# Attention half of the mixer's output projection moved to split F32R matmuls, with its operands placed in reused mixer buffers

A Trainium2 kernel in raw Bass, reviewed for correctness before it was run.

## The reference

~~~python
import math
import jax, jax.numpy as jnp
from jax import lax
import numpy as np
D_MODEL = 1024
BATCH = 1
SEQ = 256
DEPTH = 2
D_MIX = D_MODEL
D_ATTN = D_MIX // 2
D_CONV = D_MIX - D_ATTN
N_HEADS = 4
QK_NOPE = 128
QK_ROPE = 64
V_HEAD = D_ATTN // N_HEADS
Q_LORA = 256
KV_LORA = 128
CONV_WIDTH = 3
D_IN = Q_LORA + KV_LORA + QK_ROPE + 3 * D_CONV
ROPE_BASE = 10000.0
Q_BLOCK = 128
D_FF = 2816
N_EXPERTS = 8
TOP_K = 2
D_FF_EXPERT = 3584
N_DENSE = (DEPTH + 1) // 2
N_MOE = DEPTH // 2
RMS_EPS = 1e-6
LN_EPS = 1e-5
DEEPNORM_ALPHA = (2 * DEPTH) ** 0.25
DEEPNORM_BETA = (8 * DEPTH) ** -0.25
ADA_INIT_SCALE = 0.1
kernel_name = "hybrid_mla_shortconv_moe_deepnorm_adaln"
def rms_norm(x, g):
    xf = x.astype(jnp.float32)
    y = xf * lax.rsqrt(jnp.mean(xf * xf, axis=-1, keepdims=True) + RMS_EPS)
    return (y * g.astype(jnp.float32)).astype(x.dtype)
def layer_norm(x, g, b):
    xf = x.astype(jnp.float32)
    mu = jnp.mean(xf, axis=-1, keepdims=True)
    var = jnp.mean(jnp.square(xf - mu), axis=-1, keepdims=True)
    y = (xf - mu) * lax.rsqrt(var + LN_EPS) * g.astype(jnp.float32) + b.astype(jnp.float32)
    return y.astype(x.dtype)
def rope_angles(positions):
    inv_freq = ROPE_BASE ** (-jnp.arange(0, QK_ROPE, 2, dtype=jnp.float32) / QK_ROPE)
    ang = positions.astype(jnp.float32)[..., None] * inv_freq
    return jnp.cos(ang), jnp.sin(ang)
def apply_rope(x, cos, sin):
    half = x.shape[-1] // 2
    x1 = x[..., :half].astype(jnp.float32)
    x2 = x[..., half:].astype(jnp.float32)
    y = jnp.concatenate([x1 * cos - x2 * sin, x2 * cos + x1 * sin], axis=-1)
    return y.astype(x.dtype)
def causal_mla_attention(q_nope, q_rope, k_nope, k_rope, v):
    b, s, h, _ = q_nope.shape
    nb = s // Q_BLOCK
    scale = (QK_NOPE + QK_ROPE) ** -0.5
    qn = q_nope.reshape(b, nb, Q_BLOCK, h, QK_NOPE).transpose(1, 0, 2, 3, 4)
    qr = q_rope.reshape(b, nb, Q_BLOCK, h, QK_ROPE).transpose(1, 0, 2, 3, 4)
    key_pos = jnp.arange(s)
    def one_block(args):
        qn_b, qr_b, i = args
        sc = (jnp.einsum('bqhd,bkhd->bhqk', qn_b, k_nope)
              + jnp.einsum('bqhr,bkr->bhqk', qr_b, k_rope)).astype(jnp.float32) * scale
        q_pos = i * Q_BLOCK + jnp.arange(Q_BLOCK)
        mask = key_pos[None, :] <= q_pos[:, None]
        sc = jnp.where(mask[None, None], sc, jnp.finfo(jnp.float32).min)
        p = jax.nn.softmax(sc, axis=-1).astype(v.dtype)
        return jnp.einsum('bhqk,bkhd->bqhd', p, v)
    out = lax.map(one_block, (qn, qr, jnp.arange(nb)))
    return out.transpose(1, 0, 2, 3, 4).reshape(b, s, h * V_HEAD)
def causal_short_conv(u, w):
    s = u.shape[1]
    up = jnp.pad(u, ((0, 0), (CONV_WIDTH - 1, 0), (0, 0)))
    return sum(w[j] * up[:, j:j + s] for j in range(CONV_WIDTH))
def hybrid_mixer(h, cos, sin, w_in, q_norm_g, kv_norm_g, w_uq, w_ukv, conv_w, mix_norm_g, w_o):
    b, s, _ = h.shape
    z = h @ w_in
    o1 = Q_LORA
    o2 = o1 + KV_LORA
    o3 = o2 + QK_ROPE
    o4 = o3 + D_CONV
    o5 = o4 + D_CONV
    c_q, c_kv, k_rope = z[..., :o1], z[..., o1:o2], z[..., o2:o3]
    gate_b, gate_c, u = z[..., o3:o4], z[..., o4:o5], z[..., o5:]
    q = (rms_norm(c_q, q_norm_g) @ w_uq).reshape(b, s, N_HEADS, QK_NOPE + QK_ROPE)
    kv = (rms_norm(c_kv, kv_norm_g) @ w_ukv).reshape(b, s, N_HEADS, QK_NOPE + V_HEAD)
    q_nope, q_rope = q[..., :QK_NOPE], q[..., QK_NOPE:]
    k_nope, v = kv[..., :QK_NOPE], kv[..., QK_NOPE:]
    q_rope = apply_rope(q_rope, cos[:, :, None, :], sin[:, :, None, :])
    k_rope = apply_rope(k_rope, cos, sin)
    attn = causal_mla_attention(q_nope, q_rope, k_nope, k_rope, v)
    conv = gate_b * causal_short_conv(gate_c * u, conv_w)
    y = jnp.concatenate([rms_norm(attn, mix_norm_g[:D_ATTN]),
                         rms_norm(conv, mix_norm_g[D_ATTN:])], axis=-1)
    return y @ w_o
def swiglu(h, wg, wu, wd):
    return (jax.nn.silu(h @ wg) * (h @ wu)) @ wd
def top2_moe(h, router_w, router_b, wg, wu, wd):
    b, s, d = h.shape
    t = h.reshape(b * s, d)
    logits = (t @ router_w).astype(jnp.float32) + router_b.astype(jnp.float32)
    top_v, top_i = lax.top_k(logits, TOP_K)
    gates = jax.nn.softmax(top_v, axis=-1)
    combine = jnp.sum(jax.nn.one_hot(top_i, N_EXPERTS, dtype=jnp.float32) * gates[..., None], axis=1)
    combine = combine.astype(h.dtype)
    out = jnp.zeros_like(t)
    for e in range(N_EXPERTS):
        out = out + combine[:, e:e + 1] * swiglu(t, wg[e], wu[e], wd[e])
    return out.reshape(b, s, d)
def setup_inputs(seed: int = 0) -> dict:
    key = jax.random.key(seed)
    ks = iter(jax.random.split(key, 32))
    nrm = lambda shape, std: jax.random.normal(next(ks), shape, jnp.float32) * std
    gain = lambda shape: 1.0 + nrm(shape, 0.01)
    L = DEPTH
    x = nrm((BATCH, SEQ, D_MODEL), 1.0)
    c = nrm((BATCH, D_MODEL), 1.0)
    positions = (jnp.arange(SEQ, dtype=jnp.int32)[None, :]
                 + jax.random.randint(next(ks), (BATCH, 1), 0, 1024, dtype=jnp.int32))
    b_ada = nrm((L, 6, D_MODEL), 0.01)
    b_ada = b_ada.at[:, 2].add(1.0).at[:, 5].add(1.0).reshape(L, 6 * D_MODEL)
    return {
        "x": x,
        "c": c,
        "positions": positions,
        "w_in": nrm((L, D_MODEL, D_IN), D_MODEL ** -0.5),
        "q_norm_g": gain((L, Q_LORA)),
        "kv_norm_g": gain((L, KV_LORA)),
        "w_uq": nrm((L, Q_LORA, N_HEADS * (QK_NOPE + QK_ROPE)), Q_LORA ** -0.5),
        "w_ukv": nrm((L, KV_LORA, N_HEADS * (QK_NOPE + V_HEAD)), KV_LORA ** -0.5),
        "conv_w": nrm((L, CONV_WIDTH, D_CONV), CONV_WIDTH ** -0.5),
        "mix_norm_g": gain((L, D_MIX)),
        "w_o": nrm((L, D_MIX, D_MODEL), D_MIX ** -0.5 * DEEPNORM_BETA),
        "w_ada": nrm((L, D_MODEL, 6 * D_MODEL), D_MODEL ** -0.5 * ADA_INIT_SCALE),
        "b_ada": b_ada,
        "ln1_g": gain((L, D_MODEL)),
        "ln1_b": nrm((L, D_MODEL), 0.01),
        "ln2_g": gain((L, D_MODEL)),
        "ln2_b": nrm((L, D_MODEL), 0.01),
        "ffn_w_gate": nrm((N_DENSE, D_MODEL, D_FF), D_MODEL ** -0.5),
        "ffn_w_up": nrm((N_DENSE, D_MODEL, D_FF), D_MODEL ** -0.5),
        "ffn_w_down": nrm((N_DENSE, D_FF, D_MODEL), D_FF ** -0.5 * DEEPNORM_BETA),
        "moe_router_w": nrm((N_MOE, D_MODEL, N_EXPERTS), D_MODEL ** -0.5),
        "moe_router_b": nrm((N_MOE, N_EXPERTS), 0.01),
        "moe_w_gate": nrm((N_MOE, N_EXPERTS, D_MODEL, D_FF_EXPERT), D_MODEL ** -0.5),
        "moe_w_up": nrm((N_MOE, N_EXPERTS, D_MODEL, D_FF_EXPERT), D_MODEL ** -0.5),
        "moe_w_down": nrm((N_MOE, N_EXPERTS, D_FF_EXPERT, D_MODEL), D_FF_EXPERT ** -0.5 * DEEPNORM_BETA),
    }
def reference(x, c, positions, w_in, q_norm_g, kv_norm_g, w_uq, w_ukv, conv_w, mix_norm_g, w_o,
              w_ada, b_ada, ln1_g, ln1_b, ln2_g, ln2_b, ffn_w_gate, ffn_w_up, ffn_w_down,
              moe_router_w, moe_router_b, moe_w_gate, moe_w_up, moe_w_down):
    cos, sin = rope_angles(positions)
    c_act = jax.nn.silu(c)
    for l in range(DEPTH):
        mod = (c_act @ w_ada[l] + b_ada[l])[:, None, :]
        shift1, scale1, gate1, shift2, scale2, gate2 = jnp.split(mod, 6, axis=-1)
        h = x * (1 + scale1) + shift1
        y = hybrid_mixer(h, cos, sin, w_in[l], q_norm_g[l], kv_norm_g[l], w_uq[l], w_ukv[l],
                         conv_w[l], mix_norm_g[l], w_o[l])
        x = layer_norm(DEEPNORM_ALPHA * x + gate1 * y, ln1_g[l], ln1_b[l])
        h = x * (1 + scale2) + shift2
        if l % 2 == 0:
            i = l // 2
            f = swiglu(h, ffn_w_gate[i], ffn_w_up[i], ffn_w_down[i])
        else:
            i = l // 2
            f = top2_moe(h, moe_router_w[i], moe_router_b[i], moe_w_gate[i], moe_w_up[i], moe_w_down[i])
        x = layer_norm(DEEPNORM_ALPHA * x + gate2 * f, ln2_g[l], ln2_b[l])
    return x
_drawn_inputs = setup_inputs
def setup_inputs(seed=0):
    import zlib
    import numpy as np
    out = dict(_drawn_inputs(seed))
    spreads = {}
    factors = {'q_norm_g': 6.894,
     'kv_norm_g': 8.0,
     'mix_norm_g': 8.0,
     'ln1_g': 2.713,
     'ln2_g': 3.415,
     'moe_router_b': 31.567,
     'ln2_b': 2.863}
    for name, (base, spread) in spreads.items():
        noise = np.random.default_rng([zlib.crc32(name.encode()), seed]).standard_normal(out[name].shape)
        drawn = base * np.exp(spread * noise) if base else spread * noise
        out[name] = __import__('jax').numpy.asarray(drawn.astype(out[name].dtype))
    for name, factor in factors.items():
        out[name] = (out[name] * factor).astype(out[name].dtype)
    return out
~~~

## The kernel before

This version passed the check below.

Parts that the change does not touch are left out, as marked.

~~~python
from contextlib import ExitStack
import numpy as np
import concourse.bass as bass
from concourse import mybir
F32 = mybir.dt.float32
F32R = mybir.dt.float32r
I32 = mybir.dt.int32
ALU = mybir.AluOpType
ACT = mybir.ActivationFunctionType
AX_X = mybir.AxisListType.X
P = 128
D = 1024
KC = D // P
T = 256
TT = T // P
L = 2
HEADS, NOPE, ROPE, VH = 4, 128, 64, 128
HALF = ROPE // 2
Q_LORA, KV_LORA = 256, 128
ZA = Q_LORA + KV_LORA + ROPE
D_CONV = 512
CC = D_CONV // P
FF = 2816
FF_STEPS = FF // 256
E = 8
FE = 3584
E_STEPS = FE // 512
OVER = 3
ITEMS = E + OVER
SCALE = float(NOPE + ROPE) ** -0.5
ALPHA = float((2 * L) ** 0.25)
RMS_EPS, LN_EPS = 1e-6, 1e-5
MASKED = -1e30
ROPE_BASE = 10000.0
TWO_PI = 2.0 * np.pi
RING = 7
SLOT = 4096
RING_PAD = 224
HALF_PAD = 128
MIX_PAD = 40
UNIT = 1024
SRING = 4
HEAD = 4
SCATTER_BANKS = ((5, 6), (7, 2))
GATE_BANKS = (0, 7)
FF_UNITS = 6 * (FF_STEPS - 1) + 2
E_UNITS = 12 * E_STEPS
E_LOADS = 3 * E_STEPS
SMALL = (("q_norm_g", Q_LORA // P), ("kv_norm_g", KV_LORA // P), ("mix_norm_g", KC), ("conv_w", 3 * CC),
         ("ln1_g", KC), ("ln1_b", KC), ("ln2_g", KC), ("ln2_b", KC))
PRM_AT = {name: L * sum(rows for _, rows in SMALL[:n]) for n, (name, _) in enumerate(SMALL)}
PRM = L * sum(rows for _, rows in SMALL)
PRM_LOADS = len(SMALL)
VECS = 6
GATES = (2, 5)
BANK7 = [("ada", 0, 0, 0), "params", ("ada", 0, 1, 0)]
PE_ROWS = (1, 2, 3)
# ... lines 58 to 61 left out
ADA_ORDER = [("ada", l, n) for l in range(L) for n in range(2 * VECS)]
FF_ADA = [("ada", 0, 10), ("ada", 0, 11)] + [("ada", 1, n) for n in range(FF_STEPS - 2)]
EARLY = 4
MIX_UNITS = 12
MRING = 3
MIX_ADA = (((5, 6), (7,), (8, 9)), ((), (9, 10), (11,)))
# ... lines 68 to 80 left out
def trunk(nc, a, out):
    with ExitStack() as ctx:
        def sb(name, shape, dt=F32, stack=ctx):
            return stack.enter_context(nc.sbuf_tensor(name, shape, dt))
        sems = {}
        def sem(name):
            sems[name] = ctx.enter_context(nc.semaphore(name))
            return sems[name]
        ps = ctx.enter_context(nc.psum_tensor("ps", [P, 8, 512], F32))
        sb("ring_pad", [P, RING_PAD])
        ring = ExitStack()
        raw = [sb(f"raw{k}", [P, SLOT], stack=ring) for k in range(RING)]
        ring.close()
        low = [sb(f"low{k}", [P, SLOT], F32R) for k in range(RING)]
        x_sb = sb("x_sb", [P, TT, D])
        yv = sb("yv", [P, TT, D])
        h_t = sb("h_t", [P, KC, T])
        ln_g = sb("ln_g", [P, D])
        ln_b = sb("ln_b", [P, D])
        gate1 = sb("gate1", [P, D])
        front = ExitStack()
        gate2 = sb("gate2", [P, D], stack=front)
        front.close()
        hx_hi0 = sb("hx_hi0", [P, KC // 2, T], F32R)
        ada_acc = sb("ada_acc", [P, 2, D])
        ada_bias = sb("ada_bias", [P, D])
        att_tmp = sb("att_tmp", [P, D], stack=front)
        front.close()
        hx_hi1 = sb("hx_hi1", [P, KC // 2, T], F32R)
        hx_lo0 = sb("hx_lo0", [P, KC // 2, T], F32R)
        ident = sb("ident", [P, P])
        c_col = sb("c_col", [P, KC])
# ... lines 113 to 171 left out
        xn_rows = nc.dram_tensor("xn_rows", [T, D], F32, kind="Internal").ap()
        sb("mix_pad", [P, MIX_PAD])
        mix = ExitStack()
        zn = sb("zn", [P, TT, Q_LORA + KV_LORA], stack=mix)
        kr = sb("kr", [P, TT, 2, 2, ROPE], stack=mix)
        cq_t = sb("cq_t", [P, 2, T], stack=mix)
        ckv_t = sb("ckv_t", [P, T], stack=mix)
        kr_t = sb("kr_t", [P, 2, T], stack=mix)
        qr = sb("qr", [P, TT, HEADS, ROPE], stack=mix)
        qr_t = sb("qr_t", [P, 2, T], stack=mix)
        late = ExitStack()
        qn_t = sb("qn_t", [P, HEADS, T], stack=late)
        kn_t = sb("kn_t", [P, HEADS, T], stack=late)
        v_sb = sb("v_sb", [P, TT, HEADS * VH], stack=late)
        late.close()
        w_mix = sb("w_mix", [P, MRING, UNIT], F32R, mix)
        gb_t = sb("gb_t", [P, CC, T], stack=mix)
        gc_t = sb("gc_t", [P, CC, T], stack=mix)
        cv = sb("cv", [P, CC, T], stack=late)
        late.close()
        hx_lo1 = sb("hx_lo1", [P, KC // 2, T], F32R, mix)
        cu = sb("cu", [P, CC, T + 2], stack=mix)
        mix.close()
        hx_hi, hx_lo = (hx_hi0, hx_hi1), (hx_lo0, hx_lo1)
        rp_k = cu[:, 0, 2:].rearrange("p (k t r) -> p k t r", k=4, t=TT)
        rp_q = cv[:, :, :].rearrange("p k (t h r) -> p k t h r", t=TT, h=HEADS)
        p0 = zn[:, :, :].rearrange("p t n -> p (t n)")[:, 0:HEADS * P].rearrange("p (h s) -> p h s", h=HEADS)
        p1, cv_t, a_t = gb_t, gc_t, cv
        p_t0, p_t1 = qn_t, kn_t[:, :, 0:P]
        sq = h_t[:, 0:CC, :]
        ff = ExitStack()
        sb("half_pad", [P, HALF_PAD], stack=ff)
        w_hi = sb("w_hi", [P, SRING, UNIT], F32R, ff)
        h_hi = sb("h_hi", [P, KC, T], F32R, ff)
        h_lo = sb("h_lo", [P, KC, T], F32R, ff)
        sil = sb("sil", [P, 512], stack=ff)
        hid_hi = sb("hid_hi", [P, 512], F32R, ff)
        hid_lo = sb("hid_lo", [P, 512], F32R, ff)
        hid = h_t[:, 4:8, P:T]
        sel = h_t[:, 0:2, P:T]
        sel_t = h_lo[:, 0:2, P:T]
        y_hi = (h_hi[:, 0:4, P:T], h_hi[:, 4:8, P:T])
        y_lo = (hid_hi, hid_lo)
# ... lines 215 to 234 left out
        hx_hi_ready, hx_lo_ready = sem("hx_hi_ready"), sem("hx_lo_ready")
        mix_hi, mix_lo, mix_used = sem("mix_hi"), sem("mix_lo"), sem("mix_used")
        gb_ready, gc_ready, cu_ready = sem("gb_ready"), sem("gc_ready"), sem("cu_ready")
        ssq_ready, rms_ready, zn_ready = sem("ssq_ready"), sem("rms_ready"), sem("zn_ready")
        znt_mm, znt_ready = sem("znt_mm"), sem("znt_ready")
        qn_mm, kn_mm, qr_mm, v_mm = sem("qn_mm"), sem("kn_mm"), sem("qr_mm"), sem("v_mm")
        qn_ready, kn_ready, qr_ready, v_ready = (sem("qn_ready"), sem("kn_ready"), sem("qr_ready"),
                                                 sem("v_ready"))
        qrt_mm, qrt_ready = sem("qrt_mm"), sem("qrt_ready")
        score_mm, max_ready, exp_ready, prob_ready = (sem("score_mm"), sem("max_ready"), sem("exp_ready"),
                                                      sem("prob_ready"))
        pt_mm, pt_ready = sem("pt_mm"), sem("pt_ready")
        conv_ready, conv_sq, conv_scaled = sem("conv_ready"), sem("conv_sq"), sem("conv_scaled")
        gstd_ready, grr_ready = sem("gstd_ready"), sem("grr_ready")
        yc_mm, yc_ready = sem("yc_mm"), sem("yc_ready")
        attn_mm, attn_sq, attn_scaled, ya_mm = sem("attn_mm"), sem("attn_sq"), sem("attn_scaled"), sem("ya_mm")
        var_ready, std_ready = sem("var_ready"), sem("std_ready")
        silu_done, hid_done = sem("silu_done"), sem("hid_done")
        hidt_mm, hid_hi_ready, hid_lo_ready = sem("hidt_mm"), sem("hid_hi_ready"), sem("hid_lo_ready")
        logit_mm, rel_ready, expo_ready, chosen_ready = (sem("logit_mm"), sem("rel_ready"), sem("expo_ready"),
                                                         sem("chosen_ready"))
        place_mm, plan_ready = sem("place_mm"), sem("plan_ready")
        sel_ready, token_mm, selt_ready = sem("sel_ready"), sem("token_mm"), sem("selt_ready")
        rows_stored, row_ready, slot_rows_full = sem("rows_stored"), sem("row_ready"), sem("slot_rows_full")
        xg_mm, xg_ready, xg_hi_ready, xg_lo_ready = (sem("xg_mm"), sem("xg_ready"), sem("xg_hi_ready"),
                                                     sem("xg_lo_ready"))
        y_ready, y_lo_ready, scatter_mm, acc_ready = (sem("y_ready"), sem("y_lo_ready"), sem("scatter_mm"),
                                                      sem("acc_ready"))
        ff_mm, ff0_mm = sem("ff_mm"), sem("ff0_mm")
        res_added, z_ready = sem("res_added"), sem("z_ready")
        xg2_ready, xg2_hi = sem("xg2_ready"), sem("xg2_hi")
# ... lines 266 to 322 left out
        L0 = len(loads)
        def slot_of(name):
            return raw[place_of[name]][:, :]
        def low_of(name):
            return low[place_of[name]][:, :]
        def wait_load(eng, name):
# ... lines 329 to 342 left out
        XT_BANK = ((0, 2), (2, 5), (0, 2), (0, 2))
        ACT_C, DVE_C = (0, 1, 2, 3), (4, 5, 6, 7)
# ... lines 345 to 352 left out
        def bank7(use):
            return BANK7.index(use)
        def prm_col(l, name, k=0, n=1):
            base = PRM_AT[name] + l * dict(SMALL)[name] + k
            return prm[:, base:base + n]
        block = ctx.enter_context(nc.Block())
        @block.sync
        def _(sp):
            sp.dma_start(c_col[:, :], a["c"].rearrange("a (k p) -> p (a k)", p=P),
                         allow_slow_non_contiguous=True).then_inc(c_loaded, 16)
            for n, (name, parts, _) in enumerate(loads):
# ... lines 364 to 366 left out
                for lo, hi, chunks, src in parts:
                    dst = raw[n % RING][:, lo:hi].rearrange("p (c n) -> p c n", c=chunks)
                    sp.dma_start(dst, src).then_inc(half_full[n] if n < EARLY and lo == 0 else slot_full[n % RING], 16)
                if name == ("ada", 0, 3):
                    for t in range(TT):
# ... lines 372 to 436 left out
        def _(act):
# ... lines 438 to 442 left out
            def ada_init(k):
                if k >= 2:
                    act.wait_ge(bank7_full, bank7(("ada", (k - 2) // VECS, (k - 2) % VECS,
                                                   1 if (k - 2) % VECS in GATES else 0)) + 1)
                act.activation(ada_acc[:, k % 2, :], ada_bias[:, :], ACT.Copy, scale=ident[:, k:k + 1]).then_inc(ada_set, 1)
            def drain_ada(l, vec, part=0):
                use = bank7(("ada", l, vec, part))
                act.wait_ge(bank7_full, use + 1)
                if vec in GATES:
                    act.activation((gate1 if vec == 2 else gate2)[:, part * 512:(part + 1) * 512], ps[:, 7, :],
                                   ACT.Copy).then_inc(bank7_free, 1)
                else:
                    row = {0: 0, 1: 1, 3: 2, 4: 3}[vec]
                    one = vec in (1, 4)
                    act.activation(modc[:, l, row, :], ps[:, 7, 0:KC], ACT.Identity,
                                   bias=ones[:, 0:1] if one else eps[:, 2:3]).then_inc(bank7_free, 1)
                k = l * VECS + vec
                if part == (1 if vec in GATES else 0) and k + 2 < L * VECS:
                    ada_init(k + 2)
            def modulate(v, l, row, last, t):
# ... lines 463 to 469 left out
                for c in range(KC) if v >= 1 and t == 0 else ACT_C:
                    act.wait_ge(xt_mm, TT * KC * v + KC * t + (c | 3) + 1)
                    act.activation(h_t[:, c, tok], ps[:, XT_BANK[v][t] + c // 4, (c % 4) * P:(c % 4 + 1) * P], ACT.Identity,
                                   scale=scale[:, c:c + 1], bias=shift[:, c:c + 1]).then_inc(ht_ready, 1)
            def layer_std(k, t):
                act.wait_ge(var_ready, TT * k + t + 1)
# ... lines 476 to 497 left out
            drain_ada(0, 0)
            act.wait_ge(bank7_full, bank7("params") + 1)
            act.activation(prm[:, :], ps[:, 7, 0:PRM], ACT.Copy).then_inc(bank7_free, 1)
            drain_ada(0, 1)
            def mixer(l):
# ... lines 503 to 510 left out
                def unit(n):
# ... lines 512 to 514 left out
                    if n >= MRING:
                        act.wait_ge(mix_used, g - MRING + 1)
                    act.activation(w_mix[:, n % MRING, :], slot_of(name)[:, at:at + UNIT], ACT.Copy).then_inc(mix_hi, 1)
                def halve(b):
                    if b == 0:
                        act.wait_ge(ht_ready, HT[2 * l] + (8 if l == 0 else 12))
                    else:
                        act.wait_ge(ht2_ready, HT2[2 * l] + (8 if l == 0 else 4))
                    act.activation(hx_hi[b][:, :, :], h_t[:, 4 * b:4 * b + 4, :], ACT.Copy).then_inc(hx_hi_ready, 1)
                halve(0)
                unit(0)
# ... lines 526 to 538 left out
                act.activation(rms[:, 0, :], ssq[:, 0, :], ACT.Sqrt, scale=1.0 / Q_LORA, bias=eps[:, 0:1])
                act.activation(rms[:, 1, :], ssq[:, 1, :], ACT.Sqrt, scale=1.0 / KV_LORA, bias=eps[:, 0:1]).then_inc(rms_ready, 1)
                for n in range(3, 6):
                    unit(n)
                act.wait_ge(mix_used, MIX_UNITS * l + 4)
                act.activation(gb_t[:, :, :].rearrange("p c t -> p (c t)"), ps[:, 0:2, :].rearrange("p b n -> p (b n)"),
                               ACT.Copy).then_inc(gb_ready, 1)
                for n in range(6, 9):
                    unit(n)
                act.wait_ge(mix_used, MIX_UNITS * l + 8)
                act.activation(gc_t[:, :, :].rearrange("p c t -> p (c t)"), ps[:, 2:4, :].rearrange("p b n -> p (b n)"),
                               ACT.Copy).then_inc(gc_ready, 1)
                unit(9)
                unit(10)
# ... lines 553 to 555 left out
                act.activation(ckv_t[:, :], ps[:, 5, 0:T], ACT.Copy, scale=prm_col(l, "kv_norm_g"))
                act.activation(kr_t[:, :, :].rearrange("p a t -> p (a t)"), ps[:, 6, :], ACT.Copy).then_inc(znt_ready, 1)
                unit(11)
                ln_rows(2 * l)
# ... lines 560 to 564 left out
                act.activation(qn_t[:, :, :].rearrange("p c t -> p (c t)"), ps[:, 2:4, :].rearrange("p b n -> p (b n)"),
                               ACT.Copy).then_inc(qn_ready, 1)
                if l == 0:
                    drain_ada(0, 2, 1)
                act.wait_ge(v_mm, l + 1)
                act.activation(v_sb[:, :, :], ps[:, 0:2, :], ACT.Copy).then_inc(v_ready, 1)
                if l == 0:
                    drain_ada(0, 3)
                act.wait_ge(conv_ready, l + 1)
                act.activation(sq[:, :, :], cv[:, :, :], ACT.Square).then_inc(conv_sq, 1)
                act.wait_ge(bank7_full, bank7(("ssq_conv", l)) + 1)
                act.activation(gstd[:, 0, :], ps[:, 7, 0:TT], ACT.Sqrt, scale=1.0 / D_CONV,
                               bias=eps[:, 0:1]).then_inc(bank7_free, 1)
                for t in range(TT):
                    act.wait_ge(max_ready, TT * l + t + 1)
                    p = p0 if t == 0 else p1
                    for h in range(HEADS):
                        e = act.activation(p[:, h, :], p[:, h, :], ACT.Exp, scale=SCALE, bias=nmx[:, t, h:h + 1],
                                           accum_out=den[:, t, h:h + 1])
                    e.then_inc(exp_ready, 1)
                act.wait_ge(grr_ready, l + 1)
                if l >= 1:
                    act.wait_ge(x_ready, TT * 2 * l)
                for t in range(TT):
                    act.wait_ge(yc_mm, TT * l + t + 1)
                    for half, bank in enumerate(((0, 1), (3, 6))[t]):
                        e = act.activation(yv[:, t, half * 512:(half + 1) * 512], ps[:, bank, :], ACT.Copy,
                                           scale=grr[:, 0, t:t + 1])
                    e.then_inc(yc_ready, 1)
                if l == 0:
                    drain_ada(0, 4)
                else:
                    drain_ada(1, 5, 0)
                act.wait_ge(pt_mm, 3 * l + 1)
                act.activation(p_t0[:, :, 0:P], ps[:, 0, :].rearrange("p (h q) -> p h q", h=HEADS), ACT.Copy).then_inc(pt_ready, 1)
                act.wait_ge(pt_mm, 3 * l + 3)
                act.activation(p_t1[:, :, :], ps[:, 3, :].rearrange("p (h q) -> p h q", h=HEADS), ACT.Copy).then_inc(pt_ready, 1)
                if l == 1:
                    drain_ada(1, 5, 1)
                act.wait_ge(attn_mm, l + 1)
                act.activation(sq[:, 0:2, :], ps[:, 2, :].rearrange("p (h q) -> p h q", h=2), ACT.Square)
                act.activation(sq[:, 2:4, :], ps[:, 4, :].rearrange("p (h q) -> p h q", h=2), ACT.Square).then_inc(attn_sq, 1)
                act.wait_ge(bank7_full, bank7(("ssq_attn", l)) + 1)
                act.activation(gstd[:, 1, :], ps[:, 7, 0:TT], ACT.Sqrt, scale=1.0 / 512,
                               bias=eps[:, 0:1]).then_inc(bank7_free, 1)
            mixer(0)
            def ff_silu(s):
                if s == 0:
                    act.wait_ge(ff0_mm, 1)
                else:
                    act.wait_ge(unit_used, ff_first_unit(s) + 4)
                    act.wait_ge(hid_done, s)
                act.activation(sil[:, :], ps[:, 0, :], ACT.Silu).then_inc(silu_done, 1)
            def ff_hid(s):
                act.wait_ge(hid_done, s + 1)
                if s >= 1:
                    act.wait_ge(unit_used, ff_first_unit(s + 1))
                act.activation(hid_hi[:, :].rearrange("p (f n) -> p f n", f=4), hid, ACT.Copy).then_inc(hid_hi_ready, 1)
            def ff_unit(name, lo, u):
                if lo == 0:
                    wait_load(act, name)
                if u >= SRING:
                    act.wait_ge(unit_used, u - SRING + 1)
                act.activation(w_hi[:, u % SRING, :], slot_of(name)[:, lo:lo + UNIT], ACT.Copy).then_inc(unit_hi, 1)
            def drain_ff_ada(i):
                l, n = FF_ADA[i][1:]
# ... lines 631 to 637 left out
            act.wait_ge(ht_ready, HT[1] + 12)
            act.activation(h_hi[:, 0:4, :], h_t[:, 0:4, :], ACT.Copy).then_inc(h_hi_ready, 1)
            act.wait_ge(ht2_ready, HT2[1] + 4)
            act.activation(h_hi[:, 4:8, :], h_t[:, 4:8, :], ACT.Copy).then_inc(h_hi_ready, 1)
            for k in range(4):
                ff_unit(("gu", 1), k * UNIT, k)
# ... lines 644 to 665 left out
            def moe_hi(i, k):
# ... lines 667 to 670 left out
                act.activation(w_hi[:, (FF_UNITS + k) % SRING, :],
                               raw[moe_slot(m)][:, (k % 4) * UNIT:(k % 4 + 1) * UNIT], ACT.Copy).then_inc(unit_hi, 1)
            for k in range(HEAD):
                moe_hi(0, k)
# ... lines 675 to 683 left out
            def gathered(i):
# ... lines 685 to 689 left out
                act.wait_ge(xg_ready, i + 1)
                act.activation(xg_hi[:, 0:KC // 2, :], xg[:, 0:KC // 2, :], ACT.Copy).then_inc(xg_hi_ready, 1)
            gathered(0)
            def item(i, head, tail):
# ... lines 694 to 701 left out
                for k in range(HEAD if head else 0, E_UNITS):
                    moe_hi(i, k)
                    for what, j in after.get(k, ()):
# ... lines 705 to 710 left out
                        else:
                            act.wait_ge(hidt_mm, i * E_STEPS + (j + 1))
                            act.activation(hid_hi[:, :], ps[:, 2, :], ACT.Copy).then_inc(hid_hi_ready, 1)
                if tail:
                    gathered(i + 1)
# ... lines 716 to 718 left out
                for half in range(2):
                    act.activation(y_hi[half], ps[:, 3 + half, :].rearrange("p (f n) -> p f n", f=4), ACT.Copy).then_inc(y_ready, 1)
                if tail:
                    moe_hi(i + 1, 2)
# ... lines 723 to 737 left out
        def _(dve):
# ... lines 739 to 768 left out
            def modulate(v, l, row, last, t):
# ... lines 770 to 775 left out
                for c in DVE_C:
                    dve.wait_ge(xt_mm, TT * KC * v + KC * t + (c | 3) + 1)
                    dve.tensor_scalar(h_t[:, c, tok], ps[:, XT_BANK[v][t] + c // 4, (c % 4) * P:(c % 4 + 1) * P],
                                      scale[:, c:c + 1], shift[:, c:c + 1], ALU.mult, ALU.add).then_inc(ht2_ready, 1)
            def fold(v):
                l, row, name = v // 2, 2 * (v % 2), ("ln1", "ln2")[(v - 1) % 2]
# ... lines 782 to 794 left out
            def normalise(k, t):
# ... lines 796 to 798 left out
                link(dve.reciprocal(rstd[:, t:t + 1], std[:, t:t + 1]))
                dve.tensor_scalar(y, y, meanvar[:, t, 0:1], rstd[:, t:t + 1], ALU.subtract, ALU.mult).then_inc(xn_ready, 1)
            dve.memset(cu[:, :, 0:2], 0.0)
            dve.wait_ge(consts, 1)
# ... lines 803 to 840 left out
            def mixer(l, behind):
# ... lines 842 to 844 left out
                def unit(n):
                    name, at, g = mix_weight(l, n)
                    dve.wait_ge(mix_hi, g + 1)
                    dve.tensor_tensor(low_of(name)[:, at:at + UNIT], slot_of(name)[:, at:at + UNIT],
                                      w_mix[:, n % MRING, :].bitcast(F32), ALU.subtract).then_inc(mix_lo, 1)
                def halve(b):
                    dve.wait_ge(hx_hi_ready, 2 * l + b + 1)
                    dve.tensor_tensor(hx_lo[b][:, :, :], h_t[:, 4 * b:4 * b + 4, :], hx_hi[b][:, :, :].bitcast(F32),
                                      ALU.subtract).then_inc(hx_lo_ready, 1)
                if l == 0:
                    angle_table()
# ... lines 856 to 880 left out
                for n, c in sums[MIX_UNITS - 3 if l == 0 else 0:]:
                    ada_part(l, n, c, c + 1)
                dve.wait_ge(mix_used, MIX_UNITS * (l + 1))
                dve.wait_ge(gc_ready, l + 1)
                dve.tensor_tensor(cu[:, :, 2:], ps[:, 0:2, :].rearrange("p b (c t) -> p (b c) t", c=2), gc_t[:, :, :],
# ... lines 886 to 901 left out
                for c in range(CC):
                    dve.tensor_scalar(cv[:, c, :], cu[:, c, 2:], prm_col(l, "conv_w", 2 * CC + c), None, ALU.mult).then_inc(dve_order, 1)
                count[0] += CC
                for j in (1, 0):
                    dve.wait_ge(dve_order, count[0])
                    for c in range(CC):
                        dve.scalar_tensor_tensor(cv[:, c, :], cu[:, c, j:j + T], prm_col(l, "conv_w", j * CC + c),
                                                 cv[:, c, :], ALU.mult, ALU.add).then_inc(dve_order, 1)
                    count[0] += CC
                dve.wait_ge(dve_order, count[0])
                dve.wait_ge(gb_ready, l + 1)
                dve.tensor_tensor(cv[:, :, :], cv[:, :, :], gb_t[:, :, :], ALU.mult).then_inc(conv_ready, 1)
                dve.wait_ge(conv_ready, l + 1)
                for c in range(CC):
# ... lines 916 to 924 left out
                dve.wait_ge(score_mm, TT * l + 2)
                s1 = ps[:, 4:6, :].rearrange("p b (h s) -> p (b h) s", h=2)
                dve.tensor_copy(p1[:, :, 0:P], s1[:, :, 0:P])
                link(dve.tensor_tensor(p1[:, :, P:T], s1[:, :, P:T], mask, ALU.add))
                link(dve.tensor_reduce(mx[:, 1, :], p1[:, :, :], AX_X, ALU.max))
                dve.tensor_scalar(nmx[:, 1, :], mx[:, 1, :], -SCALE, None, ALU.mult).then_inc(max_ready, 1)
                dve.wait_ge(bank7_free, bank7(("ssq_conv", l)) + 1)
                dve.reciprocal(grr[:, 0, :], gstd[:, 0, :]).then_inc(grr_ready, 1)
                for t in range(TT):
                    dve.wait_ge(exp_ready, TT * l + t + 1)
                    link(dve.reciprocal(rden[:, t, :], den[:, t, :]))
                    p = p0 if t == 0 else p1
                    for h in range(HEADS):
                        ins = dve.tensor_scalar(p[:, h, :], p[:, h, :], rden[:, t, h:h + 1], None, ALU.mult)
                    ins.then_inc(prob_ready, 1)
                dve.wait_ge(pt_mm, 3 * l + 2)
                dve.tensor_copy(p_t0[:, :, P:T], ps[:, 1, :].rearrange("p (h q) -> p h q", h=HEADS)).then_inc(pt_ready, 1)
                dve.wait_ge(attn_mm, l + 1)
                dve.wait_ge(attn_sq, l + 1)
                for h in range(HEADS):
                    ins = dve.tensor_scalar(a_t[:, h, :], ps[:, 2 + 2 * (h // 2), (h % 2) * T:(h % 2 + 1) * T],
                                            prm_col(l, "mix_norm_g", h), None, ALU.mult)
                ins.then_inc(attn_scaled, 1)
                dve.wait_ge(yc_ready, TT * (l + 1))
                if l >= 1:
                    dve.wait_ge(x_ready, TT * 2 * l)
                dve.wait_ge(bank7_free, bank7(("ada", l, 2, 1)) + 1)
                for t in range(TT):
                    link(dve.tensor_tensor(yv[:, t, :], yv[:, t, :], gate1[:, :], ALU.mult))
                    link(dve.scalar_tensor_tensor(yv[:, t, :], x_sb[:, t, :], ALPHA, yv[:, t, :], ALU.mult, ALU.add))
                dve.wait_ge(bank7_free, bank7(("ssq_attn", l)) + 1)
                link(dve.reciprocal(grr[:, 1, :], gstd[:, 1, :]))
                def gated(t, half, cols):
                    dve.wait_ge(ya_mm, 2 * TT * l + 2 * t + half + 1)
                    link(dve.scalar_tensor_tensor(att_tmp[:, cols], ps[:, (0, 5)[t] + half, :], grr[:, 1, t:t + 1],
                                                  gate1[:, cols], ALU.mult, ALU.mult))
                    link(dve.tensor_tensor(yv[:, t, cols], yv[:, t, cols], att_tmp[:, cols], ALU.add))
                fold(2 * l + 1)
# ... lines 963 to 969 left out
            def ff_unit(name, lo, u):
                dve.wait_ge(unit_hi, u + 1)
                dve.tensor_tensor(low_of(name)[:, lo:lo + UNIT], slot_of(name)[:, lo:lo + UNIT],
                                  w_hi[:, u % SRING, :].bitcast(F32), ALU.subtract).then_inc(unit_lo, 1)
            def hidden(n):
                dve.wait_ge(silu_done, n + 1)
                dve.tensor_tensor(hid, ps[:, 1, :].rearrange("p (f n) -> p f n", f=4),
                                  sil[:, :].rearrange("p (f n) -> p f n", f=4), ALU.mult).then_inc(hid_done, 1)
            def hidden_lo(n, value):
                dve.wait_ge(hid_hi_ready, n + 1)
                dve.tensor_tensor(hid_lo[:, :].rearrange("p (f n) -> p f n", f=4), value,
                                  hid_hi[:, :].bitcast(F32).rearrange("p (f n) -> p f n", f=4),
                                  ALU.subtract).then_inc(hid_lo_ready, 1)
            dve.wait_ge(x_loaded, 16 * TT)
            mixer(0, lambda t: None)
            for half in range(2):
                c0 = slice(4 * half, 4 * half + 4)
                dve.wait_ge(h_hi_ready, half + 1)
                dve.tensor_tensor(h_lo[:, c0, :], h_t[:, c0, :], h_hi[:, c0, :].bitcast(F32),
                                  ALU.subtract).then_inc(h_lo_ready, 1)
            for k in range(4):
                ff_unit(("gu", 1), k * UNIT, k)
# ... lines 992 to 1027 left out
            def moe_lo(i, k):
# ... lines 1029 to 1032 left out
                dve.tensor_tensor(low[moe_slot(m)][:, part], raw[moe_slot(m)][:, part],
                                  w_hi[:, q, :].bitcast(F32), ALU.subtract).then_inc(unit_lo, 1)
            def head_lo(t):
                moe_lo(0, 2 * t)
# ... lines 1037 to 1050 left out
            for t in range(TT):
                dve.tensor_scalar(expo[:, t, :], logit[:, t, :], top[:, t, 0:1], None, ALU.subtract).then_inc(rel_ready, 1) \
                    if t == TT - 1 else dve.tensor_scalar(expo[:, t, :], logit[:, t, :], top[:, t, 0:1], None, ALU.subtract)
                dve.tensor_scalar(above[:, t, :], logit[:, t, :], top[:, t, 1:2], None, ALU.is_gt)
# ... lines 1055 to 1216 left out
        def _(pe):
# ... lines 1218 to 1267 left out
            pe.wait_ge(prm_loaded, 16 * PRM_LOADS)
            pe.transpose(ps[:, 7, 0:PRM], prm_rows[:, :], ident[0:PRM, 0:PRM]).then_inc(bank7_full, 1)
            wait_load(pe, ("ada", 0, 2))
            for _ in range(3):
# ... lines 1272 to 1274 left out
            turn_input(0, 1)
            def three(o, x_hi, x_lo, hi, lo, first, last):
                pe.matmul(o, x_lo, hi, start=first, stop=False, skip_group_check=True)
                pe.matmul(o, x_hi, lo, start=False, stop=False, skip_group_check=True)
                return pe.matmul(o, x_hi, hi, start=False, stop=last, skip_group_check=True)
            def mixer(l):
# ... lines 1281 to 1294 left out
                def channels(first, bank):
                    for k in range(4):
# ... lines 1297 to 1301 left out
                        for n in range(CC):
                            for c in range(2):
                                cols, cc = slice(n * P, (n + 1) * P), (2 * k + c) % 4
                                m = three(ps[:, bank + n // 2, (n % 2) * T:(n % 2 + 1) * T], hi[:, c, cols], lo[:, c, cols],
                                          hx_hi[k // 2][:, cc, :], hx_lo[k // 2][:, cc, :],
                                          k == 0 and n % 2 == 0 and c == 0, k == 3 and n % 2 == 1 and c == 1)
                        m.then_inc(mix_used, 1)
                channels(0, 0)
                channels(4, 2)
# ... lines 1311 to 1372 left out
                for t in range(TT):
                    for c in range(CC):
                        m = pe.matmul(ps[:, 7, t:t + 1], sq[:, c, t * P:(t + 1) * P], ones[:, 0:1],
                                      start=(c == 0), stop=(c == CC - 1))
                m.then_inc(bank7_full, 1)
                pe.wait_ge(conv_scaled, l + 1)
                pe.wait_ge(v_ready, l + 1)
# ... lines 1380 to 1394 left out
                    m = pe.transpose(ps[:, 0, h * P:(h + 1) * P], p0[:, h, :], ident[:, :])
                m.then_inc(pt_mm, 1)
                pe.wait_ge(prob_ready, TT * l + 2)
                pe.wait_ge(yc_ready, TT * l + 2)
                for bank, s in ((1, 0), (3, 1)):
                    for h in range(HEADS):
                        m = pe.transpose(ps[:, bank, h * P:(h + 1) * P], p1[:, h, s * P:(s + 1) * P], ident[:, :])
                    m.then_inc(pt_mm, 1)
                if l == 1:
                    ada(1, 5, 1)
                pe.wait_ge(pt_ready, 3 * (l + 1))
                for h in range(HEADS):
                    bank, o = 2 + 2 * (h // 2), (h % 2) * T
                    pe.matmul(ps[:, bank, o:o + T], v_sb[:, 0, h * VH:(h + 1) * VH], p_t0[:, h, :], start=True, stop=False)
                    m = pe.matmul(ps[:, bank, o + P:o + T], v_sb[:, 1, h * VH:(h + 1) * VH], p_t1[:, h, :], start=False, stop=True)
                m.then_inc(attn_mm, 1)
                pe.wait_ge(attn_sq, l + 1)
                use_bank7(("ssq_attn", l))
                for t in range(TT):
                    for c in range(HEADS):
                        m = pe.matmul(ps[:, 7, t:t + 1], sq[:, c, t * P:(t + 1) * P], ones[:, 0:1],
                                      start=(c == 0), stop=(c == HEADS - 1))
                m.then_inc(bank7_full, 1)
                pe.wait_ge(attn_scaled, l + 1)
                wait_load(pe, ("oa", l))
                oa = slot_of(("oa", l)).rearrange("p (c n) -> p c n", c=4)
                for t in range(TT):
                    for half in range(2):
                        for c in range(4):
                            if t == 1 and half == 1 and c == 2:
                                turn_input(2 * l + 1, 0)
                            m = pe.matmul(ps[:, (0, 5)[t] + half, :], a_t[:, c, t * P:(t + 1) * P],
                                          oa[:, c, half * 512:(half + 1) * 512], start=(c == 0), stop=(c == 3))
                        m.then_inc(ya_mm, 1)
            mixer(0)
            def ff_first(t, what):
                w = slot_of(("gu", 0))[:, what * 2048:(what + 1) * 2048].rearrange("p (c n) -> p c n", c=KC)
                for f in range(2):
                    for c in range(KC):
                        pe.wait_ge(*chunk_ready(1, t, c))
                        m = pe.matmul(ps[:, what, f * T + t * P:f * T + (t + 1) * P], w[:, c, f * P:(f + 1) * P],
                                      h_t[:, c, t * P:(t + 1) * P], start=(c == 0), stop=(c == KC - 1))
                return m
            def ff_rows(s, what, bank):
                for k in range(2):
                    u = ff_first_unit(s) + 2 * what + k
                    pe.wait_ge(unit_lo, u + 1)
                    hi = w_hi[:, u % SRING, :].rearrange("p (c n) -> p c n", c=4)
                    at = (2 * what + k) * UNIT
                    lo = low_of(("gu", s))[:, at:at + UNIT].rearrange("p (c n) -> p c n", c=4)
# ... lines 1445 to 1451 left out
            def ff_down(s):
                pe.wait_ge(hid_lo_ready, s + 1)
                last = s == FF_STEPS - 1
                def part(f, t, half):
                    u = (FF_UNITS - 2 if last else ff_first_unit(s + 1) + 4) + f
                    pe.wait_ge(unit_lo, u + 1)
# ... lines 1458 to 1471 left out
                else:
                    for f in range(2):
# ... lines 1474 to 1476 left out
                        m.then_inc(unit_used, 1)
            def ff_ada(i, part):
                l, n = FF_ADA[i][1:]
                if n % 2 and (part == 0 or n // 2 in GATES):
# ... lines 1481 to 1521 left out
            pe.matmul(ps[:, 4, 64 + 2 * E:64 + 3 * E], ones[:, :], chosen[:, 0, :], start=True, stop=False)
            pe.matmul(ps[:, 4, 64 + 2 * E:64 + 3 * E], ones[:, :], chosen[:, 1, :], start=False, stop=True).then_inc(place_mm, 1)
            def gather(i):
                pe.wait_ge(sel_ready, i + 1)
# ... lines 1526 to 1623 left out
_INS = ['x', 'c', 'positions', 'w_in', 'q_norm_g', 'kv_norm_g', 'w_uq', 'w_ukv', 'conv_w', 'mix_norm_g', 'w_o',
        'w_ada', 'b_ada', 'ln1_g', 'ln1_b', 'ln2_g', 'ln2_b', 'ffn_w_gate', 'ffn_w_up', 'ffn_w_down',
        'moe_router_w', 'moe_router_b', 'moe_w_gate', 'moe_w_up', 'moe_w_down']
def kernel(**inputs):
# ... lines 1628 to 1633 left out
    for name in _INS:
        v = _np.ascontiguousarray(inputs[name])
        arrays[f"in_{name}_dram"] = v
        args[name] = nc.dram_tensor(f"in_{name}_dram", v.shape, _mybir.dt.from_np(v.dtype), kind="ExternalInput").ap()
    out = nc.dram_tensor("out_0_dram", (1, T, D), _mybir.dt.float32, kind="ExternalOutput").ap()
# ... lines 1639 to 1642 left out
~~~

## The change

The attention half of the output projection was a plain fp32 matmul. It is now three F32R products of high and low parts, the scheme already used for the mixer's input channels. ScalarE rounds each weight unit and each head scaled by `mix_norm_g` to a high part, VectorE subtracts to get the low part, and TensorE accumulates through `three`. No new SBUF is taken: the weight high parts live in `h_t`'s upper half, `hx_lo0` and the `gc_t` and `gb_t` areas, and the head parts live in `w_mix`. `attn_mm` now counts one per PSUM bank, so splitting the first two heads can overlap the attention matmuls of the last two, and the sum of squares moves behind the first projection block.

~~~diff
--- before.py
+++ after.py
@@ -93,9 +93,13 @@
         ring.close()
         low = [sb(f"low{k}", [P, SLOT], F32R) for k in range(RING)]
         x_sb = sb("x_sb", [P, TT, D])
         yv = sb("yv", [P, TT, D])
-        h_t = sb("h_t", [P, KC, T])
+        turned = ExitStack()
+        h_t = sb("h_t", [P, KC, T], stack=turned)
+        turned.close()
+        sb("h_front", [P, KC // 2, T])
+        w_oa0 = sb("w_oa0", [P, UNIT], F32R)
         ln_g = sb("ln_g", [P, D])
         ln_b = sb("ln_b", [P, D])
         gate1 = sb("gate1", [P, D])
         front = ExitStack()
@@ -184,20 +188,25 @@
         kn_t = sb("kn_t", [P, HEADS, T], stack=late)
         v_sb = sb("v_sb", [P, TT, HEADS * VH], stack=late)
         late.close()
         w_mix = sb("w_mix", [P, MRING, UNIT], F32R, mix)
-        gb_t = sb("gb_t", [P, CC, T], stack=mix)
-        gc_t = sb("gc_t", [P, CC, T], stack=mix)
+        gb_t = sb("gb_t", [P, CC, T], stack=late)
+        gc_t = sb("gc_t", [P, CC, T], stack=late)
+        late.close()
+        w_oa3 = sb("w_oa3", [P, UNIT], F32R, mix)
+        w_oa2 = sb("w_oa2", [P, UNIT], F32R, mix)
         cv = sb("cv", [P, CC, T], stack=late)
         late.close()
         hx_lo1 = sb("hx_lo1", [P, KC // 2, T], F32R, mix)
         cu = sb("cu", [P, CC, T + 2], stack=mix)
         mix.close()
+        w_oa = (w_oa0[:, :], hx_lo0[:, :, :].rearrange("p c t -> p (c t)"), w_oa2[:, :], w_oa3[:, :])
+        a_hi, a_lo = (w_mix[:, k, :].rearrange("p (h t) -> p h t", h=HEADS) for k in (2, 1))
         hx_hi, hx_lo = (hx_hi0, hx_hi1), (hx_lo0, hx_lo1)
         rp_k = cu[:, 0, 2:].rearrange("p (k t r) -> p k t r", k=4, t=TT)
         rp_q = cv[:, :, :].rearrange("p k (t h r) -> p k t h r", t=TT, h=HEADS)
         p0 = zn[:, :, :].rearrange("p t n -> p (t n)")[:, 0:HEADS * P].rearrange("p (h s) -> p h s", h=HEADS)
-        p1, cv_t, a_t = gb_t, gc_t, cv
+        p1, cv_t = gb_t, gc_t
         p_t0, p_t1 = qn_t, kn_t[:, :, 0:P]
         sq = h_t[:, 0:CC, :]
         ff = ExitStack()
         sb("half_pad", [P, HALF_PAD], stack=ff)
@@ -246,8 +255,9 @@
         pt_mm, pt_ready = sem("pt_mm"), sem("pt_ready")
         conv_ready, conv_sq, conv_scaled = sem("conv_ready"), sem("conv_sq"), sem("conv_scaled")
         gstd_ready, grr_ready = sem("gstd_ready"), sem("grr_ready")
         yc_mm, yc_ready = sem("yc_mm"), sem("yc_ready")
+        oa_hi, oa_lo, a_hi_ready = sem("oa_hi"), sem("oa_lo"), sem("a_hi_ready")
         attn_mm, attn_sq, attn_scaled, ya_mm = sem("attn_mm"), sem("attn_sq"), sem("attn_scaled"), sem("ya_mm")
         var_ready, std_ready = sem("var_ready"), sem("std_ready")
         silu_done, hid_done = sem("silu_done"), sem("hid_done")
         hidt_mm, hid_hi_ready, hid_lo_ready = sem("hidt_mm"), sem("hid_hi_ready"), sem("hid_lo_ready")
@@ -581,8 +591,14 @@
                     for h in range(HEADS):
                         e = act.activation(p[:, h, :], p[:, h, :], ACT.Exp, scale=SCALE, bias=nmx[:, t, h:h + 1],
                                            accum_out=den[:, t, h:h + 1])
                     e.then_inc(exp_ready, 1)
+                def out_unit(c):
+                    act.activation(w_oa[c], slot_of(("oa", l))[:, c * UNIT:(c + 1) * UNIT], ACT.Copy).then_inc(oa_hi, 1)
+                act.wait_ge(mix_used, MIX_UNITS * (l + 1))
+                wait_load(act, ("oa", l))
+                out_unit(0)
+                out_unit(1)
                 act.wait_ge(grr_ready, l + 1)
                 if l >= 1:
                     act.wait_ge(x_ready, TT * 2 * l)
                 for t in range(TT):
@@ -598,13 +614,21 @@
                 act.wait_ge(pt_mm, 3 * l + 1)
                 act.activation(p_t0[:, :, 0:P], ps[:, 0, :].rearrange("p (h q) -> p h q", h=HEADS), ACT.Copy).then_inc(pt_ready, 1)
                 act.wait_ge(pt_mm, 3 * l + 3)
                 act.activation(p_t1[:, :, :], ps[:, 3, :].rearrange("p (h q) -> p h q", h=HEADS), ACT.Copy).then_inc(pt_ready, 1)
+                out_unit(2)
+                out_unit(3)
                 if l == 1:
                     drain_ada(1, 5, 1)
-                act.wait_ge(attn_mm, l + 1)
-                act.activation(sq[:, 0:2, :], ps[:, 2, :].rearrange("p (h q) -> p h q", h=2), ACT.Square)
-                act.activation(sq[:, 2:4, :], ps[:, 4, :].rearrange("p (h q) -> p h q", h=2), ACT.Square).then_inc(attn_sq, 1)
+                for b in range(2):
+                    act.wait_ge(attn_mm, 2 * l + b + 1)
+                    for h in (2 * b, 2 * b + 1):
+                        act.activation(a_hi[:, h, :], ps[:, 2 + 2 * b, (h % 2) * T:(h % 2 + 1) * T], ACT.Copy,
+                                       scale=prm_col(l, "mix_norm_g", h)).then_inc(a_hi_ready, 1)
+                for b in range(2):
+                    act.wait_ge(attn_scaled, HEADS * l + 2 * b + 2)
+                    e = act.activation(sq[:, 2 * b:2 * b + 2, :], ps[:, 2 + 2 * b, :].rearrange("p (h q) -> p h q", h=2), ACT.Square)
+                e.then_inc(attn_sq, 1)
                 act.wait_ge(bank7_full, bank7(("ssq_attn", l)) + 1)
                 act.activation(gstd[:, 1, :], ps[:, 7, 0:TT], ACT.Sqrt, scale=1.0 / 512,
                                bias=eps[:, 0:1]).then_inc(bank7_free, 1)
             mixer(0)
@@ -936,16 +960,24 @@
                     p = p0 if t == 0 else p1
                     for h in range(HEADS):
                         ins = dve.tensor_scalar(p[:, h, :], p[:, h, :], rden[:, t, h:h + 1], None, ALU.mult)
                     ins.then_inc(prob_ready, 1)
+                def out_unit(c):
+                    part = slice(c * UNIT, (c + 1) * UNIT)
+                    dve.wait_ge(oa_hi, 4 * l + c + 1)
+                    dve.tensor_tensor(low_of(("oa", l))[:, part], slot_of(("oa", l))[:, part], w_oa[c].bitcast(F32),
+                                      ALU.subtract).then_inc(oa_lo, 1)
+                out_unit(0)
+                out_unit(1)
                 dve.wait_ge(pt_mm, 3 * l + 2)
                 dve.tensor_copy(p_t0[:, :, P:T], ps[:, 1, :].rearrange("p (h q) -> p h q", h=HEADS)).then_inc(pt_ready, 1)
-                dve.wait_ge(attn_mm, l + 1)
-                dve.wait_ge(attn_sq, l + 1)
+                out_unit(2)
+                out_unit(3)
                 for h in range(HEADS):
-                    ins = dve.tensor_scalar(a_t[:, h, :], ps[:, 2 + 2 * (h // 2), (h % 2) * T:(h % 2 + 1) * T],
-                                            prm_col(l, "mix_norm_g", h), None, ALU.mult)
-                ins.then_inc(attn_scaled, 1)
+                    dve.wait_ge(a_hi_ready, HEADS * l + 2 * (h // 2) + 2)
+                    dve.scalar_tensor_tensor(a_lo[:, h, :], ps[:, 2 + 2 * (h // 2), (h % 2) * T:(h % 2 + 1) * T],
+                                             prm_col(l, "mix_norm_g", h), a_hi[:, h, :].bitcast(F32),
+                                             ALU.mult, ALU.subtract).then_inc(attn_scaled, 1)
                 dve.wait_ge(yc_ready, TT * (l + 1))
                 if l >= 1:
                     dve.wait_ge(x_ready, TT * 2 * l)
                 dve.wait_ge(bank7_free, bank7(("ada", l, 2, 1)) + 1)
@@ -1406,27 +1438,31 @@
                 for h in range(HEADS):
                     bank, o = 2 + 2 * (h // 2), (h % 2) * T
                     pe.matmul(ps[:, bank, o:o + T], v_sb[:, 0, h * VH:(h + 1) * VH], p_t0[:, h, :], start=True, stop=False)
                     m = pe.matmul(ps[:, bank, o + P:o + T], v_sb[:, 1, h * VH:(h + 1) * VH], p_t1[:, h, :], start=False, stop=True)
-                m.then_inc(attn_mm, 1)
-                pe.wait_ge(attn_sq, l + 1)
-                use_bank7(("ssq_attn", l))
-                for t in range(TT):
-                    for c in range(HEADS):
-                        m = pe.matmul(ps[:, 7, t:t + 1], sq[:, c, t * P:(t + 1) * P], ones[:, 0:1],
-                                      start=(c == 0), stop=(c == HEADS - 1))
-                m.then_inc(bank7_full, 1)
-                pe.wait_ge(attn_scaled, l + 1)
-                wait_load(pe, ("oa", l))
-                oa = slot_of(("oa", l)).rearrange("p (c n) -> p c n", c=4)
+                    if h % 2 == 1:
+                        m.then_inc(attn_mm, 1)
+                low = low_of(("oa", l))
                 for t in range(TT):
                     for half in range(2):
                         for c in range(4):
                             if t == 1 and half == 1 and c == 2:
                                 turn_input(2 * l + 1, 0)
-                            m = pe.matmul(ps[:, (0, 5)[t] + half, :], a_t[:, c, t * P:(t + 1) * P],
-                                          oa[:, c, half * 512:(half + 1) * 512], start=(c == 0), stop=(c == 3))
+                            if t == 0 and half == 0:
+                                pe.wait_ge(oa_lo, 4 * l + c + 1)
+                                pe.wait_ge(attn_scaled, HEADS * l + c + 1)
+                            cols, tok = slice(half * 512, (half + 1) * 512), slice(t * P, (t + 1) * P)
+                            m = three(ps[:, (0, 5)[t] + half, :], a_hi[:, c, tok], a_lo[:, c, tok], w_oa[c][:, cols],
+                                      low[:, c * UNIT + half * 512:c * UNIT + (half + 1) * 512], c == 0, c == 3)
                         m.then_inc(ya_mm, 1)
+                        if t == 0 and half == 0:
+                            pe.wait_ge(attn_sq, l + 1)
+                            use_bank7(("ssq_attn", l))
+                            for tt in range(TT):
+                                for c in range(HEADS):
+                                    m = pe.matmul(ps[:, 7, tt:tt + 1], sq[:, c, tt * P:(tt + 1) * P], ones[:, 0:1],
+                                                  start=(c == 0), stop=(c == HEADS - 1))
+                            m.then_inc(bank7_full, 1)
             mixer(0)
             def ff_first(t, what):
                 w = slot_of(("gu", 0))[:, what * 2048:(what + 1) * 2048].rearrange("p (c n) -> p c n", c=KC)
                 for f in range(2):
~~~

## The check

The check is the build for the chip, then a run in the instruction-level simulator with its race detector on. The run must end, and the outputs must be finite and agree with the reference within bounds. The ways it can end:

A. it passes
B. a data race: two accesses to the same memory (SBUF, PSUM or DRAM) that nothing orders, a PSUM bank conflict among them
C. a semaphore race: a wait that different increments can meet, or an increment or clear that is not ordered with a wait and can change what the wait sees
D. deadlock or hang: instructions wait on each other for ever, whether the build finds the cycle, the simulator stops, or the run times out
E. NaN or inf turns up in an output or on the way
F. wrong values: finite, but they differ from the reference by more than the check allows
G. a read of memory that was never written or still holds another tile's data, or an access out of bounds
H. the build refuses the kernel: no space, an operand or instruction that the hardware rules do not allow, or a check of the builder such as low-precision accumulation
I. the chip stops the program with an error

## The review, before the run

The riskiest part is the buffer reuse, because every new operand lies over an older tensor and only semaphores separate them.

**Layout.** `late` allocates `qn_t`, `kn_t` and `v_sb`, 1024 words each, and closes. `w_mix` `[P, 3, 1024]` then takes the same 3072 words. So `w_mix[:, 0]` is `qn_t`, `w_mix[:, 1]` is `kn_t` and `w_mix[:, 2]` is `v_sb`. With `for k in (2, 1)`, `a_hi` lies on `v_sb` and `a_lo` lies on `kn_t`.

**`a_lo` over `p_t1`: safe.** `a_lo[:, h, :]` covers words 256h to 256h+255, which are exactly `kn_t[:, h, :]`. Only head h reads that part as `p_t1`. VectorE writes heads 0 and 1 after `a_hi_ready` reaches 4l+2, hence after the first `attn_mm`.

**`a_hi` over `v_sb`: not safe.**
- `v_sb` is `[P, TT, HEADS * VH]`, so its index is t·512 + h·128. It is token-major, not head-major.
- `a_hi[:, 1, :]` is words 256 to 511, which is `v_sb[:, 0, 256:512]`: the first token tile's values for heads 2 and 3.
- ScalarE writes it after `act.wait_ge(attn_mm, 2 * l + b + 1)` with b = 0. The first increment comes from `if h % 2 == 1: m.then_inc(attn_mm, 1)` at h = 1.
- TensorE still has to read `v_sb[:, 0, h * VH:(h + 1) * VH]` for h = 2 and h = 3. Nothing orders those reads before the write.
- `out_unit(2)` and `out_unit(3)` may delay ScalarE in practice, but they are no ordering. The old code had one increment after head 3.
- Slot 0 would have been head-aligned with `p_t0`. Waiting for 2l+2 before the first write would have served.

An allocator running downwards would not rescue the design. `w_oa0` would then be `h_t[:, 0:4]`, which is `sq`, and ScalarE's squares would overwrite a weight that TensorE still reads.

**Other buffers, closed:**
- `w_oa0` (`h_t[:, 4:8]`) and `hx_lo0` are written after `mix_used` reaches 12(l+1). Their last read is at t=1, half=1, c=0 and c=1, ahead of `turn_input(2 * l + 1, 0)` in TensorE order. The later `h_t` writes wait on `xt_mm`.
- `w_oa2` over `cv_t` and `w_oa3` over `p1` are written after `pt_mm` reaches 3l+3. That follows the p1 transposes and, through `yc_ready`, the convolution matmuls.
- `low_of` is updated in place only after `oa_hi`, so ScalarE has finished reading that unit.

**Counts per layer:** `attn_mm` 2, `a_hi_ready` 4, `attn_scaled` 4, `oa_hi` 4, `oa_lo` 4, `attn_sq` 1, `ya_mm` 4. The visible waits match over both layers. Hidden lines could still use the old `attn_mm` scale, but both visible users were changed.

**PSUM:** Bank 2 goes from TensorE to ScalarE (`a_hi`), then VectorE (`a_lo`), then ScalarE (square), each step behind a semaphore. Bank 4 does the same. Banks 0 and 1 are free at `pt_ready` 3(l+1). Bank 2 is transposed into only after TensorE has waited for `attn_sq`. The order of bank 7 uses is unchanged.

**Deadlock:** TensorE's first block needs `oa_lo` and `attn_scaled`. VectorE makes both from ScalarE work, and the TensorE counts which that work waits for, `mix_used`, `pt_mm` and `attn_mm` among them, all come before that block. No cycle is visible. When the `oa` load is issued lies in omitted lines.

**Operands and numerics:** The matmul operands are F32R throughout, `ACT.Copy` with a per-partition scale is already used for `ckv_t`, and the subtraction gives `ps*g - a_hi`. The column slices of `low` and `w_oa[c]` agree, and `start` falls on the first product of c = 0. The local name `low` hides the outer list only inside that function, while `low_of` keeps the outer one.

The least trusted place is the first `a_hi` write under the split `attn_mm` wait.

Chances: A 6%, B 86%, C 1%, D 2%, E 0.5%, F 2%, G 1%, H 1%, I 0.5%.

Forecast: B.

## The result

The version read memory that it had not written, or went out of bounds.

~~~text
RuntimeError: Attempt to read data for sbuf tensor v_sb (id: 103) accessed memory that's potentially conflicting with
  - w_mix (line 84, 
~~~

## The repair

A later version passed the same check. Against the failing version:

~~~diff
--- before.py
+++ after.py
@@ -194,19 +194,19 @@
         late.close()
         w_oa3 = sb("w_oa3", [P, UNIT], F32R, mix)
         w_oa2 = sb("w_oa2", [P, UNIT], F32R, mix)
         cv = sb("cv", [P, CC, T], stack=late)
         late.close()
         hx_lo1 = sb("hx_lo1", [P, KC // 2, T], F32R, mix)
         cu = sb("cu", [P, CC, T + 2], stack=mix)
         mix.close()
         w_oa = (w_oa0[:, :], hx_lo0[:, :, :].rearrange("p c t -> p (c t)"), w_oa2[:, :], w_oa3[:, :])
-        a_hi, a_lo = (w_mix[:, k, :].rearrange("p (h t) -> p h t", h=HEADS) for k in (2, 1))
+        a_hi, a_lo = hx_lo1, w_mix[:, 1, :].rearrange("p (h t) -> p h t", h=HEADS)
         hx_hi, hx_lo = (hx_hi0, hx_hi1), (hx_lo0, hx_lo1)
         rp_k = cu[:, 0, 2:].rearrange("p (k t r) -> p k t r", k=4, t=TT)
         rp_q = cv[:, :, :].rearrange("p k (t h r) -> p k t h r", t=TT, h=HEADS)
         p0 = zn[:, :, :].rearrange("p t n -> p (t n)")[:, 0:HEADS * P].rearrange("p (h s) -> p h s", h=HEADS)
         p1, cv_t = gb_t, gc_t
         p_t0, p_t1 = qn_t, kn_t[:, :, 0:P]
         sq = h_t[:, 0:CC, :]
         ff = ExitStack()
         sb("half_pad", [P, HALF_PAD], stack=ff)
@@ -966,18 +966,19 @@
                     dve.wait_ge(oa_hi, 4 * l + c + 1)
                     dve.tensor_tensor(low_of(("oa", l))[:, part], slot_of(("oa", l))[:, part], w_oa[c].bitcast(F32),
                                       ALU.subtract).then_inc(oa_lo, 1)
                 out_unit(0)
                 out_unit(1)
                 dve.wait_ge(pt_mm, 3 * l + 2)
                 dve.tensor_copy(p_t0[:, :, P:T], ps[:, 1, :].rearrange("p (h q) -> p h q", h=HEADS)).then_inc(pt_ready, 1)
                 out_unit(2)
                 out_unit(3)
+                dve.wait_ge(attn_mm, 2 * (l + 1))
                 for h in range(HEADS):
                     dve.wait_ge(a_hi_ready, HEADS * l + 2 * (h // 2) + 2)
                     dve.scalar_tensor_tensor(a_lo[:, h, :], ps[:, 2 + 2 * (h // 2), (h % 2) * T:(h % 2 + 1) * T],
                                              prm_col(l, "mix_norm_g", h), a_hi[:, h, :].bitcast(F32),
                                              ALU.mult, ALU.subtract).then_inc(attn_scaled, 1)
                 dve.wait_ge(yc_ready, TT * (l + 1))
                 if l >= 1:
                     dve.wait_ge(x_ready, TT * 2 * l)
                 dve.wait_ge(bank7_free, bank7(("ada", l, 2, 1)) + 1)
~~~

## Which parts matter

Each of these was run through the same check:

- only the part of the repair at lines 203 to 203 (from `a_hi, a_lo = (w_mix[:, k, :].rearrange("p (h t) -> p h t", h=HEADS) fo`) of the failing version: passed the check
- only the part of the repair at lines 975 to 975 (from `for h in range(HEADS):`) of the failing version: read memory that it had not written, or went out of bounds, as before

## Why

**The fault.** `a_hi` was put on memory that TensorE was still reading as `v_sb`. The line is `a_hi, a_lo = (w_mix[:, k, :].rearrange("p (h t) -> p h t", h=HEADS) for k in (2, 1))`.

`qn_t`, `kn_t` and `v_sb` are allocated on `late`, 1024 words each. `late` closes, and `w_mix` with its three slots of 1024 words takes the same space. Slot 2, which holds `a_hi`, therefore lies on `v_sb`.

The two tensors are indexed differently:
- `a_hi[:, h, :]` covers words 256h to 256h+255.
- `v_sb[:, t, h * VH:(h + 1) * VH]` covers words 512t + 128h to 512t + 128h + 127.
- `a_hi` head 0 thus covers token tile 0 of `v_sb` for heads 0 and 1, already read. `a_hi` head 1 covers words 256 to 511, which is token tile 0 for heads 2 and 3.

**The order of events.** The change made `attn_mm` count per bank: `if h % 2 == 1: m.then_inc(attn_mm, 1)`. After head 1 the semaphore reaches 2l+1. ScalarE passes `act.wait_ge(attn_mm, 2 * l + b + 1)` with b = 0 and writes `a_hi` heads 0 and 1.

TensorE still has to read `v_sb[:, 0, h * VH:(h + 1) * VH]` for heads 2 and 3. Nothing orders those reads before the write. The simulator refuses a read of bytes that belong to another tensor, so it stops on "Attempt to read data for sbuf tensor v_sb" and names `w_mix`.

The "line 84" beside `w_mix` counts out to the `return` inside the helper `sb`. It marks an allocation, not the offending write.

**The repair.** `a_hi` moves to `hx_lo1`, and `a_lo` stays in slot 1. Run alone, this part passed, so it decides the matter.

It is a cure. `hx_lo1` occupies the space of `cv`, where the old `a_t` stood, and the attention matmuls read neither `cv` nor `hx_lo1`. Judging by the name of `conv_scaled`, whose increment lies in omitted lines, the convolution is finished with `cv` by then: TensorE passes `pe.wait_ge(conv_scaled, l + 1)` before the attention matmuls, and ScalarE waits on those.

The other part, `dve.wait_ge(attn_mm, 2 * (l + 1))`, failed as before when run alone. It holds back VectorE's `a_lo` writes, while the harmful write is ScalarE's.

The check does not need that wait. `a_lo` lies on `kn_t` with the same 256-word block per head, of which `p_t1` uses the first 128 words, and VectorE writes a pair of heads only after `a_hi_ready` shows that pair's bank finished.

Another small repair follows from the arithmetic, not run: making ScalarE wait for 2l+2 before its first `a_hi` write.

**Not settled.** The message is cut off. It names neither the layer, nor the refused matmul, nor the write. By the arithmetic only the token-tile-0 reads of heads 2 and 3 can collide. "Potentially conflicting" also leaves open whether the write had landed or had only claimed the bytes.

## On a chip

Yes, it could: the Trainium skill's page "Trainium Architecture — The Big Picture" calls unsynchronised access by two engines to the same memory a real hazard, and here TensorE could read ScalarE's rounded head 1 as `v_sb` values of heads 2 and 3 and give a wrong attention output without an error. By the code, no semaphore prevents it. Whether the write would win in practice depends on timing that nothing shown measures.

## The review in hindsight

The review found the cause and chose another letter. The deciding step was to compare the two index formulas: "`a_hi[:, 1, :]` is words 256 to 511, which is `v_sb[:, 0, 256:512]`", set against the increment at h = 1. It also declared `a_lo` over `kn_t` safe, and the run with only the `a_hi` line changed bears that out.

The flaw is the last step, from cause to symptom. Having found "Nothing orders those reads before the write", it gave the race 86% and the ownership report 1%.

It did not ask what the simulator does when the writer uses one tensor's name and the reader another's for the same bytes. The layout paragraph already said that `v_sb` and `w_mix` are separate allocations over the same words. A simulator that refuses reads of bytes belonging to another tensor can stop on such an overlap before any race is reported, so G deserved a large share.

## What to carry to other kernels

When a semaphore that used to fire once at the end is split so that work starts earlier, go over every buffer, newly placed or old, that the work released early overwrites, and ask which reads the old single increment would have covered. Compare word ranges under both layouts: a head-major tensor over a head-major one may allow release head by head, if each head's words coincide and no other reader is left, while over a token-major tensor one head's words can hold values that later heads still read. An unordered write into reused memory under a second tensor name may be reported as a refused read rather than as a race.
